# A change to a kernel

A Trainium2 kernel in raw Bass. Each change is traced through the code before it is run; then its result is given, and at the end why.

## The inputs

From the reference program:

~~~python
D_MODEL = 1024
BATCH = 1
SEQ = 512
DEPTH = 1
GDN_HEADS = 8
GDN_DK = 128
GDN_DV = 128
GDN_CONV = 4
CHUNK = 64
SC_WIDTH = D_MODEL
SC_CONV = 3
D_FF_RAW = (8 * D_MODEL + 2) // 3
D_FF = (D_FF_RAW + 255) // 256 * 256
EPS = 1e-6
N_MOD = 6
QK_W = GDN_HEADS * GDN_DK
V_W = GDN_HEADS * GDN_DV
QKV_W = 2 * QK_W + V_W
Q_OFF = 0
K_OFF = Q_OFF + QK_W
V_OFF = K_OFF + QK_W
Z_OFF = V_OFF + V_W
A_OFF = Z_OFF + V_W
BETA_OFF = A_OFF + GDN_HEADS
SCB_OFF = BETA_OFF + GDN_HEADS
SCC_OFF = SCB_OFF + SC_WIDTH
SCX_OFF = SCC_OFF + SC_WIDTH
GA_OFF = SCX_OFF + SC_WIDTH
GB_OFF = GA_OFF + D_MODEL
IN_COLS = GB_OFF + D_MODEL
DEPTH_2 = 2
N_MIXERS = 4
NORM_EPS = 1e-6
ROPE_THETA = 10000.0
HEAD_DIM = 64
NEG_INF = -1e30
POOL_WINDOWS = (2, 4, 8, 16)
POOL_GROUP = D_MODEL // len(POOL_WINDOWS)
DIFF_HEADS = D_MODEL // (2 * HEAD_DIM)
DIFF_SUBLN_EPS = 1e-5
Q_BLOCK = 128
LRU_WIDTH = D_MODEL
LRU_BLOCKS = D_MODEL // HEAD_DIM
LRU_BLOCK_DIM = LRU_WIDTH // LRU_BLOCKS
LRU_CONV = 4
def setup_inputs(seed=0):
    out = dict(first_inputs(seed))
    for name, value in second_inputs(seed + 1).items():
        if name != "x":
            out[name + "_2"] = value
    return out
def setup_inputs(seed=0):
    import zlib
    import numpy as np
    out = dict(_drawn_inputs(seed))
    spreads = {}
    factors = {'norm1_w': 6.455,
     'gdn_norm_w': 64.0,
     'norm2_w': 64.0,
     'diff_lam_q1_2': 4.619,
     'diff_lam_k1_2': 3.298,
     'diff_lam_k2_2': 2.911,
     'ffn_conv_b_2': 4.737,
     'gdn_a_log': 3.138}
    for name, (base, spread) in spreads.items():
        noise = np.random.default_rng([zlib.crc32(name.encode()), seed]).standard_normal(out[name].shape)
        drawn = base * np.exp(spread * noise) if base else spread * noise
        out[name] = jnp.asarray(drawn.astype(out[name].dtype))
    for name, factor in factors.items():
        out[name] = (out[name] * factor).astype(out[name].dtype)
    return out
~~~

## The kernel

This version passes the check below. Parts that the changes do not touch are left out, as marked.

~~~python
from contextlib import ExitStack
import numpy as np
import concourse.bass as bass
from concourse import mybir
F32, F32R, I32 = mybir.dt.float32, mybir.dt.float32r, mybir.dt.int32
ALU = mybir.AluOpType
ACT = mybir.ActivationFunctionType
AX_X = mybir.AxisListType.X
MULT, ADD, SUB = ALU.mult, ALU.add, ALU.subtract
P = 128
T = 512
D = 1024
KD = D // P
NC = T // P
H = 8
FF = 2816
KF = FF // P
UPS = KF // 2
RING = 4
WINDOWS = (2, 4, 8, 16)
EDGE = WINDOWS[-1] // 2
LEVELS = 6
EPS = 1e-6
SUBLN_EPS = 1e-5
LAM_INIT = 0.8 - 0.6 * float(np.exp(-0.3))
Q0, K0, V0, Z0 = 0, D, 2 * D, 3 * D
AB0 = 4 * D
SCB0 = AB0 + 2 * H
SCC0, SCX0 = SCB0 + D, SCB0 + 2 * D
GA0, GB0 = SCB0 + 3 * D, SCB0 + 4 * D
SH1, SC1, G1, SH2, SC2, G2, SHF, SCF = range(0, 64, 8)
V_BADA, V_BADAF, V_N1, V_N2, V_NF, V_C, V_MIX, V_PSC, V_FIN = 0, 48, 64, 72, 80, 88, 96, 112, 120
V_CONV, V_SCONV, V_GNW, V_SUB = 128, 224, 248, 249
V_FCW = (256, 384)
# ... lines 35 to 41 stand in the diff
S_HALF, S_GNW, S_PI2, S_SUB, S_LAM = 0, 1, 2, 3, 4
S_DT = 5
S_MS, S_RSTD, S_KSQ, S_KSS, S_KN = 8, 12, 16, 20, 24
S_EG, S_ELAST, S_ELEFT, S_LEFT, S_OMS, S_ON = 28, 32, 36, 40, 44, 48
S_KB, S_KBEG, S_KDEC, S_G = 52, 56, 60, 64
S_MAX, S_NEG, S_SUM, S_REC, S_L = 16, 20, 24, 28, 32
def constants():
    s, c = np.arange(P)[:, None], np.arange(P)[None, :]
    tile = np.zeros((P, C_COL + 8), np.float32)
# ... lines 51 to 53 left out
    tile[:, C_LOW:C_LOW + P] = np.where(c >= s, 0.0, FORBIDDEN)
    tile[:, C_L1:C_L1 + P] = (s % 2 == 0) & (c == s + 1)
    inv = (np.float32(10000.0) ** (-np.arange(0, 64, 2, dtype=np.float32) / np.float32(64))).astype(np.float32)
# ... lines 57 to 62 stand in the diff
        masks[:, n, :] = (s // (2 * b) == c // (2 * b)) & (s % (2 * b) < b) & (c % (2 * b) >= b)
    t = np.arange(T)
    edges = [w / (np.minimum(t + w // 2, T) - np.maximum(t - w // 2, 0)) for w in WINDOWS]
# ... lines 66 to 68 left out
    def __init__(self, n0, step=0, i=0):
        self.n0, self.step, self.i = n0, step, i
        self.slot, self.raw = n0 % RING, n0 % 2
        self.before = n0 + step * i
        self.loads = n0 // 2 + (step // 2) * i
    def ahead(self):
        return Tile(self.n0 + RING, self.step, self.i)
class Stage:
    def __init__(self, tile0, tiles, base, banks, times):
        self.tile0, self.tiles, self.base, self.banks, self.times = tile0, tiles, base, banks, times
    def tile(self, t, i):
        return Tile(self.tile0 + t, self.tiles, i) if self.times > 1 else Tile(self.tile0 + t)
    def out(self, j, i):
        b = self.banks[j]
        loop = self.banks.count(b) * i if self.times > 1 else 0
        return b, self.base[b] + self.banks[:j].count(b) + loop
    def after_first(self):
        base = [n + self.banks.count(b) for b, n in enumerate(self.base)]
# ... lines 87 to 90 left out
    def stage(self, tiles, banks, times=1):
# ... lines 92 to 97 left out
DVE_STEPS = ["g_col", "kss", "decay_arg", "g_left", "kb", "kb_decay", "lower", "u_pairs", "u0", "q_g", "qk"]
# ... lines 99 to 134 left out
def step(steps, name, h):
    return len(steps) * h + (2 + steps.index(name))
def heads(steps, h):
    return len(steps) * h + 1
def block_kernel(nc, a, out):
    stream = Stream()
    AB = stream.stage(1, [0])
    QKVZ = stream.stage(4, [1, 0, 1, 0])
    HEAD = stream.stage(8, [0, 1] * 4, H - 1)
    LAST = stream.stage(4, [0, 1] * 2)
    GATE_B = stream.stage(4, [0, 1] * 2, 2)
    GATE = stream.stage(8, [0, 1] * 4, 2)
    WO = stream.stage(4, [0, 1, 5, 6], 2)
    UP = [stream.stage(4, [0, 1, 5, 6], UPS)]
    DOWN = [stream.stage(12, [0, 1] * 2, 2)]
    POOLW = stream.stage(2, [0, 1] * 4)
    UP.append(stream.stage(4, [0, 1, 5, 6], UPS))
    DOWN.append(stream.stage(12, [0, 1] * 2, 2))
    ATT_Q = stream.stage(3, [0, 1, 0])
# ... lines 154 to 156 left out
    ATT_WO = stream.stage(1, [0, 1] * 4)
# ... lines 158 to 160 left out
    N_MIX, N_FFN, N_OUT1, N_POOL, N_FFN0, N_ATT, N_FFN1, N_OUT2 = range(8)
    SPLIT_NORMS = (N_MIX, N_FFN, N_FFN0, N_ATT, N_FFN1)
    POOL_SUMS = (N_MIX, N_FFN, N_OUT1, N_ATT, N_OUT2)
    DVE_SUMS = (N_POOL, N_FFN0, N_FFN1)
    SCALED_NORMS = (N_MIX, N_FFN, N_OUT1, N_FFN0, N_ATT, N_FFN1, N_OUT2)
    def split_base(r):
        return KD * SPLIT_NORMS.index(r)
    def scaled_base(r):
        return KD * SCALED_NORMS.index(r)
# ... lines 170 to 174 left out
    with ctx:
# ... lines 176 to 187 left out
        h_hi = sb("h_hi", [P, KD, T], F32R)
        h_lo = sb("h_lo", [P, KD, T], F32R)
        cst = sb("cst", [P, C_COL + 8])
        masks = sb("masks", [P, LEVELS, P])
        vec = sb("vec", [P, 4 * P])
        mod = sb("mod", [P, 64])
        wsc = sb("wsc", [P, 3, KD])
# ... lines 195 to 203 left out
        sq_sum = sb("sq_sum", [P, T])
        sq_tmp = sb("sq_tmp", [P, T])
        tmp = sb("tmp", [P, 6, T])
        wide = place[0]
# ... lines 208 to 213 stand in the diff
        ada0_sum = sb("ada0_sum", [P, 2 * D], at=wide + 18432 + 65536)
        ab_f = sb("ab_f", [P, T], at=wide)
        ab = [sb(f"ab{n}", [P, NC, 2 * H], at=wide + 2048 + 256 * n) for n in range(7)]
# ... lines 217 to 225 left out
        ada_w = sb("ada_w", [P, 2, KD // 2, P], at=work + 2048 * len(names))
# ... lines 227 to 255 left out
        def bank(b):
            return ps[:, b, :]
        def chunks(v):
            return v.rearrange("p (n c) -> p n c", n=NC)
        def part(v, n):
            return v[:, P * n:P * n + P]
# ... lines 262 to 265 left out
        def col4(c):
            return small[:, c:c + NC]
        def dyn(buf, m):
            if isinstance(m, int):
                return buf[:, m]
            return buf[:, bass.ds(m, 1), :].rearrange("p o t -> p (o t)")
        def col(buf, c):
            return buf[:, c:c + 1] if isinstance(c, int) else buf[:, bass.ds(c, 1)]
        def head_cols(tok, c):
            if isinstance(c, int):
                return tok[:, :, c]
            return tok[:, :, bass.ds(c, 1)].rearrange("p n o -> p (n o)")
        def sem(name):
            return ctx.enter_context(nc.semaphore(name))
        w_landed = [sem("w_landed0"), sem("w_landed1")]
        hi_ready, lo_ready = sem("hi_ready"), sem("lo_ready")
        tile_done = sem("tile_done")
        out_used = {b: sem(f"out_used{b}") for b in (0, 1, 5, 6)}
        cst_in, pack_in, x_in, ab_in = sem("cst_in"), sem("pack_in"), sem("x_in"), sem("ab_in")
        ada_in = [sem(f"ada_in{n}") for n in range(4)]
        edges_in, pos_in, lam_in_s, out_done = sem("edges_in"), sem("pos_in"), sem("lam_in_s"), sem("out_done")
        pro_pe, pro_act, pro_dve, pro_pool = sem("pro_pe"), sem("pro_act"), sem("pro_dve"), sem("pro_pool")
        x_even, x_odd = sem("x_even"), sem("x_odd")
        ada0_own, ab_act, ab_dve, ab_pe = sem("ada0_own"), sem("ab_act"), sem("ab_dve"), sem("ab_pe")
# ... lines 290 to 296 stand in the diff
        ada_land = [sem("ada_land0"), sem("ada_land1")]
        ada_own = sem("ada_own")
        sc_split, mixed, mix_hi, mix_lo = sem("sc_split"), sem("mixed"), sem("mix_hi"), sem("mix_lo")
        f_act, f_dve, f_hi, f_lo = sem("f_act"), sem("f_dve"), sem("f_hi"), sem("f_lo")
        pl_dve, pl_pool, pl_hi, pl_lo = sem("pl_dve"), sem("pl_pool"), sem("pl_hi"), sem("pl_lo")
        t_pe, t_dve, t_act, t_pool = sem("t_pe"), sem("t_dve"), sem("t_act"), sem("t_pool")
        rp_pe, rp_act, rp_dve, wo_add = sem("rp_pe"), sem("rp_act"), sem("rp_dve"), sem("wo_add")
        fin_pe, fin_act = sem("fin_pe"), sem("fin_act")
        wo_out, pl_out = sem("wo_out"), sem("pl_out")
        def rows(w):
            return w.rearrange("(k p) c -> p k c", p=P)
        w_in, w_ada, w_ada_f = rows(a["w_in"][0]), rows(a["w_ada"][0]), rows(a["w_ada_f"])
# ... lines 309 to 317 left out
        def double(engine, bufs, n):
            src, dst = bufs[0] if n == 0 else bufs[1 + (n - 1) % 2], bufs[1 + n % 2]
            back, ahead, cut = (1, 0, 1) if n == 0 else (1 << (n - 1), 1 << (n - 1), 1 << n)
            lo, hi = cut, T + 2 * EDGE - cut
# ... lines 322 to 324 left out
        def _(sp):
# ... lines 326 to 367 left out
            for t in range(2):
                tile = POOLW.tile(t, 0)
                sp.wait_ge(lo_ready, tile.before - 1)
                dst = raw[:, tile.raw].rearrange("p (g k e) c -> p (g k) (e c)", g=2, k=2)
# ... lines 372 to 380 left out
            def wo_rows(stage, i, h):
                tile = stage.tile(0, i)
                sp.wait_ge(lo_ready, tile.before - 1)
                sp.dma_start(raw[:, tile.raw], w_ao[bass.ds(h * P, P), :].rearrange("p (m c) -> p m c", c=P))\
                  .then_inc(w_landed[tile.raw], 16)
            for t, which in enumerate((1, 0, 2)):
                load(ATT_0.tile(t, 0), cols(w_qkv, P + which * D))
            with sp.Fori(0, H - 2) as i:
                wo_rows(ATT_H, i, i)
                for t, which in enumerate((1, 0, 2)):
                    load(ATT_H.tile(1 + t, i), cols(w_qkv, i * P + (which * D + 2 * P)))
# ... lines 392 to 397 left out
            sp.wait_ge(out_done, 16 * KD)
        @block.gpsimd
# ... lines 400 to 455 stand in the diff
                    add(w, w, cact[:, 1, 4 * half:4 * half + 4].unsqueeze(2).to_broadcast([P, 4, P]), MULT)
                    add(w[:, 0:2], w[:, 0:2], w[:, 2:4])
                    add(w[:, 0] if half else ada_s[:, j], w[:, 0], w[:, 1])
# ... lines 459 to 465 stand in the diff
                    if n >= 2:
                        pool.wait_ge(g_pe, step(PE_STEPS, f"y{n - 2}", h))
# ... lines 468 to 475 stand in the diff
                nc.gpsimd.tensor_tensor(col4(S_ON), col4(S_OMS), minus_half, ALU.pow).then_inc(g_pool, 1)
# ... lines 477 to 499 stand in the diff
                nc.gpsimd.tensor_tensor(col4(S_ON), col4(S_OMS), minus_half, ALU.pow).then_inc(t_pool, 1)
            def add_projection(stage, i, h):
# ... lines 502 to 507 left out
            with pool.Fori(0, H - 2) as i:
                add_projection(ATT_H, i, i)
                att_head(i + 1)
# ... lines 511 to 517 stand in the diff
            def split(tile):
                if isinstance(tile.before, int) and tile.before >= N_TILES:
                    return
                act.wait_ge(w_landed[tile.raw], 16 * tile.loads + 16)
                if tile.n0 >= RING:
                    act.wait_ge(tile_done, tile.before - 3)
                nc.scalar.activation(w_hi[:, tile.slot], raw[:, tile.raw], ACT.Copy).then_inc(hi_ready, 1)
            def next_tile(stage, t, i):
                tile = stage.tile(t, i)
                split(tile.ahead())
                act.wait_ge(tile_done, tile.before + 1)
                return stage.out(t, i)
# ... lines 530 to 557 stand in the diff
            act.dma_start(cst[:], a["const_tile"]).then_inc(cst_in, 16)
            act.dma_start(masks[:], a["const_masks"]).then_inc(cst_in, 16)
# ... lines 560 to 563 left out
            for first, src in ((V_BADA, by_tile(a["b_ada"][0])), (V_BADAF, by_tile(a["b_ada_f"])),
# ... lines 565 to 572 left out
                act.dma_start(pack[first % P:first % P + src.shape[0], first // P, :], src).then_inc(pack_in, 16)
# ... lines 574 to 576 left out
            for m in range(1, KD, 2):
                act.wait_ge(pro_pe, m + 1)
                nc.scalar.activation(x[:, m], bank(m), ACT.Copy).then_inc(x_odd, 1)
            act.wait_ge(pro_dve, 3)
            nc.scalar.activation(cact[:, 0], vec[:, V_C:V_C + KD], ACT.Tanh, scale=0.5).then_inc(pro_act, 1)
# ... lines 582 to 588 stand in the diff
            act.wait_ge(ab_dve, 1)
            nc.scalar.activation(ab[1][:], ab[0][:], ACT.Abs).then_inc(ab_act, 1)
            act.wait_ge(ab_act, 1)
            nc.scalar.activation(ab[1][:], ab[1][:], ACT.Exp, scale=-1.0).then_inc(ab_act, 1)
            act.wait_ge(ab_in, 32)
            nc.scalar.activation(alog[:], alog[:], ACT.Exp).then_inc(ab_act, 1)
            def conv_tap(stage, t, i, n, hh):
                b, before = stage.out(t, i)
                act.wait_ge(tile_done, stage.tile(t, i).before + 1)
                nc.scalar.activation(conv_bufs[n][:], bank(b), ACT.Copy, scale=col(vec, hh + (V_CONV + 72 + 8 * n)))\
                  .then_inc(cv_act, 1)
            def conv_tanh(stage, t, i, n, hh):
                b, before = stage.out(t, i)
                act.wait_ge(out_used[b], before + 1)
                if not (isinstance(hh, int) and hh == 0 and n == 0):
                    act.wait_ge(cv_dve, 10 * hh + 3 * n)
                nc.scalar.activation(gd["th"][:], conv_bufs[n][:], ACT.Tanh, scale=0.5).then_inc(cv_act, 1)
            def z_tile(stage, t, i, hh):
                b, before = stage.out(t, i)
                act.wait_ge(tile_done, stage.tile(t, i).before + 1)
                nc.scalar.activation(gd["z_g"][:], bank(b), ACT.Copy, scale=small[:, S_GNW:S_GNW + 1]).then_inc(cv_act, 1)
                act.wait_ge(cv_dve, 10 * hh + 9)
                nc.scalar.activation(gd["th"][:], bank(b), ACT.Tanh, scale=0.5).then_inc(out_used[b], 1)
# ... lines 612 to 614 left out
            for n in range(3):
                split(QKVZ.tile(n, 0).ahead())
                conv_tap(QKVZ, n, 0, n, 0)
                conv_tanh(QKVZ, n, 0, n, 0)
            split(QKVZ.tile(3, 0).ahead())
            z_tile(QKVZ, 3, 0, 0)
            def head(stage, i, h):
                more = stage is HEAD
                def ahead(t):
                    split(stage.tile(t, i).ahead())
# ... lines 625 to 673 left out
                nc.scalar.activation(gd["dec"][:], bank(3), ACT.Square).then_inc(g_act, 1)
                if more:
# ... lines 676 to 678 left out
                    nc.scalar.activation(dyn(ga_t, h), bank(b), ACT.Tanh, scale=0.5).then_inc(out_used[b], 1)
                after_dve("o_scale")
                nc.scalar.activation(dyn(og_hi, h), gd["low_d"][:], ACT.Copy).then_inc(g_act, 1)
# ... lines 682 to 686 left out
                else:
                    b, before = next_tile(stage, 3, i)
                    nc.scalar.activation(dyn(ga_t, h), bank(b), ACT.Tanh, scale=0.5).then_inc(out_used[b], 1)
            with act.Fori(0, H - 1) as h:
                head(HEAD, h, h)
            head(LAST, 0, H - 1)
            act.wait_ge(out_used[LAST.out(2, 0)[0]], LAST.out(2, 0)[1] + 1)
            act.wait_ge(g_dve, heads(DVE_STEPS, H))
            nc.scalar.activation(sc_hi[:], sc_out[:], ACT.Copy).then_inc(sc_split, 1)
            act.wait_ge(sc_split, 2)
            with act.Fori(0, 2) as i:
                for t in range(4):
                    b, before = next_tile(GATE_B, t, i)
                    nc.scalar.activation(dyn(gb_t, 4 * i + t), bank(b), ACT.Tanh, scale=0.5).then_inc(out_used[b], 1)
            with act.Fori(0, 2) as i:
                for m in range(4):
                    split(GATE.tile(2 * m, i).ahead())
# ... lines 704 to 712 stand in the diff
                nc.scalar.activation(tmp[:, 1], tmp[:, 0], ACT.Abs).then_inc(rp_act, 1)
                act.wait_ge(rp_act, 2)
                nc.scalar.activation(at["cos"][:], tmp[:, 1], ACT.Sin, bias=small[:, S_PI2:S_PI2 + 1], scale=-1.0)\
                  .then_inc(rp_act, 1)
            def feed_forward(f):
                base = 0 if f == 0 else 2 * UPS + 4 * UPS * (f - 1)
                with act.Fori(0, UPS) as i:
                    for j in range(2):
                        b, before = next_tile(UP[f], 2 * j, i)
                        if f == 0:
                            nc.scalar.activation(tmp[:, j], bank(b), ACT.Tanh, scale=0.5).then_inc(f_act, 1)
                        else:
                            nc.scalar.activation(tmp[:, 2 + j], bank(b), ACT.Identity,
                                                 bias=col(vec, 2 * i + (V_FCB + KF * (f - 1) + j)),
                                                 scale=col(vec, 2 * i + (V_FCW[f - 1] + KF + j))).then_inc(f_act, 1)
                            act.wait_ge(out_used[b], before + 1)
                            nc.scalar.activation(tmp[:, j], tmp[:, 2 + j], ACT.Gelu).then_inc(f_act, 1)
                        split(UP[f].tile(2 * j + 1, i).ahead())
                        b, before = UP[f].out(2 * j + 1, i)
                        act.wait_ge(out_used[b], before + 1)
# ... lines 733 to 747 stand in the diff
                act.wait_ge(pl_dve, POOL_STEP[m // 2])
                nc.scalar.activation(p_hi[:, m], pool_d[:, m], ACT.Copy, scale=col(vec, V_MIX + m)).then_inc(pl_hi, 1)
            for m in range(KD):
                b, before = POOLW.out(m, 0)
                act.wait_ge(out_used[b], before + 1)
                square(N_FFN0, m)
            for t in range(2):
                split(POOLW.tile(t, 0).ahead())
            normed_hi(N_FFN0)
# ... lines 757 to 760 left out
            def rope_tile(stage, t, j, i, n, name):
                tile = stage.tile(t, i)
                split(tile.ahead())
# ... lines 764 to 771 left out
                nc.scalar.activation(at[name][:], at["rot"][:], ACT.Copy).then_inc(rp_act, 1)
# ... lines 773 to 788 left out
            def att_head(stage, i, h, wo, nxt):
                t0, j0 = (1, KD) if wo else (0, 0)
                for q in range(NC):
# ... lines 792 to 796 left out
                    for c in range(2):
                        s = 2 * (q % 2) + c
                        e = nc.scalar.activation(prob[:, q % 2, c], bank(2 + s), ACT.Exp, bias=small[:, S_NEG + s:S_NEG + s + 1],
                                                 scale=0.125, accum_out=small[:, S_SUM + s:S_SUM + s + 1])
# ... lines 801 to 828 left out
            for m in range(KD):
                b, before = ATT_WO.out(m, 0)
                act.wait_ge(out_used[b], before + 1)
                square(N_FFN1, m)
            split(ATT_WO.tile(0, 0).ahead())
            normed_hi(N_FFN1)
# ... lines 835 to 838 left out
        def _(dve):
            def split(tile):
                if isinstance(tile.before, int) and tile.before >= N_TILES:
                    return
                dve.wait_ge(hi_ready, tile.before + 1)
                nc.vector.tensor_tensor(w_lo[:, tile.slot], raw[:, tile.raw], w_hi[:, tile.slot].bitcast(F32), SUB)\
                  .then_inc(lo_ready, 1)
            def next_tile(stage, t, i):
                tile = stage.tile(t, i)
                split(tile.ahead())
# ... lines 849 to 884 stand in the diff
                    dve.wait_ge(n_hi, split_base(r) + m + 1)
                    nc.vector.tensor_tensor(h_lo[:, m], tmp[:, 2 + m % 4], h_hi[:, m].bitcast(F32), SUB).then_inc(h_ready, 1)
                for m in range(KD):
                    if m >= 4:
                        if r == N_OUT2:
                            dve.wait_ge(fin_pe, m - 3)
                        else:
                            dve.wait_ge(h_ready, split_base(r) + m - 3)
                    nc.vector.scalar_tensor_tensor(tmp[:, 2 + m % 4], x[:, m], vec[:, gain + m:gain + m + 1], bank(3), MULT, MULT)\
                      .then_inc(n_ht, 1)
                    if r in SPLIT_NORMS and m:
                        lo(m - 1)
                if r in SPLIT_NORMS:
                    lo(KD - 1)
            nc.vector.memset(raw[:], 0.0).then_inc(pro_dve, 1)
            nc.vector.memset(small[:], 0.0).then_inc(pro_dve, 1)
            for m in range(0, KD, 2):
                dve.wait_ge(pro_pe, m + 1)
                nc.vector.tensor_copy(x[:, m], bank(m)).then_inc(x_even, 1)
# ... lines 904 to 917 left out
            for turn, n in enumerate((0, 2, 3)):
                dve.wait_ge(ada_in[n], 16)
                total = ada0_sum[:, T * n:T * n + T]
                for k in range(KD):
                    src = ada0[:, k, T * n:T * n + T]
                    if k == 0:
                        nc.vector.tensor_scalar(total, src, cact[:, 1, k:k + 1], None, MULT).then_inc(ada0_own, 1)
                    else:
                        dve.wait_ge(ada0_own, KD * turn + k)
                        nc.vector.scalar_tensor_tensor(total, src, cact[:, 1, k:k + 1], total, MULT, ADD).then_inc(ada0_own, 1)
                if turn == 1:
                    mean_squares(N_MIX)
            split(Tile(0))
            split(Tile(1))
            dve.wait_ge(pro_pe, 10)
            nc.vector.tensor_tensor(mod[:, 0:16], bank(1)[:, 0:16], vec[:, V_BADA:V_BADA + 16], ADD).then_inc(pro_dve, 1)
# ... lines 934 to 940 stand in the diff
            b, before = next_tile(AB, 0, 0)
            nc.vector.tensor_scalar(ab_f[0:2 * H], bank(b)[0:2 * H], small[0:2 * H, S_DT:S_DT + 1], None, ADD)\
# ... lines 943 to 997 left out
            for n in range(3):
                split(QKVZ.tile(n, 0).ahead())
                conv_taps(QKVZ, n, 0, n, 0)
                conv_silu(n, 0)
            split(QKVZ.tile(3, 0).ahead())
            z_silu(QKVZ, 3, 0, 0)
            def head(stage, i, h):
                more = stage is HEAD
                scx, scb = (4, 5) if more else (1, 2)
                def ahead(t):
                    split(stage.tile(t, i).ahead())
# ... lines 1009 to 1032 left out
                def own(name):
# ... lines 1034 to 1062 left out
                for n in range(NC):
                    qk = nc.vector.scalar_tensor_tensor(part(gd["qk_t"], n), part(bank(6), n), small[:, S_KN + n:S_KN + n + 1],
# ... lines 1065 to 1162 left out
            with dve.Fori(0, 2) as i:
                for t in range(4):
                    split(GATE_B.tile(t, i).ahead())
# ... lines 1166 to 1181 left out
            with dve.Fori(0, 2) as i:
                for t in range(4):
                    b, before = WO.out(t, i)
                    tile = WO.tile(t, i)
                    xm = dyn(x, 4 * i + t)
# ... lines 1187 to 1205 left out
            def feed_forward(f):
                base = 0 if f == 0 else 2 * UPS + 4 * UPS * (f - 1)
                own = 2 * UPS * (f - 1)
                with dve.Fori(0, UPS) as i:
                    for j in range(2):
# ... lines 1211 to 1227 left out
                        else:
                            dve.wait_ge(f_act, 4 * i + (base + 2 * j + 2))
                            nc.vector.tensor_tensor(gu, tmp[:, j], bank(bu), MULT).then_inc(out_used[bu], 1)
# ... lines 1231 to 1233 left out
                def down(i):
                    for m in range(4):
                        for c in range(2):
                            split(DOWN[f].tile(3 * m + c, i).ahead())
                        last = DOWN[f].tile(3 * m + 2, i)
                        dve.wait_ge(tile_done, last.before + 1)
                        b, before = DOWN[f].out(m, i)
                        xm = dyn(x, 4 * i + m)
                        if f == 0:
                            nc.vector.scalar_tensor_tensor(xm, bank(b), col(mod, 4 * i + (G2 + m)), xm, MULT, ADD)\
                              .then_inc(out_used[b], 1)
                        else:
                            nc.vector.tensor_tensor(xm, xm, bank(b), ADD).then_inc(out_used[b], 1)
                        split(last.ahead())
# ... lines 1248 to 1250 left out
                    down(0)
                    down(1)
# ... lines 1253 to 1259 stand in the diff
            nc.vector.tensor_copy(pos_f[32:33], pos_i[0:1]).then_inc(rp_dve, 1)
            nc.vector.memset(win[0][:], 0.0).then_inc(pl_dve, 1)
            token_factor(N_POOL)
# ... lines 1263 to 1265 left out
            inside = slice(EDGE, EDGE + T)
# ... lines 1267 to 1270 left out
            def less_centre(bufs, group, count):
# ... lines 1272 to 1276 left out
                nc.vector.scalar_tensor_tensor(pool_d[:, 2 * group:2 * group + 2], total[:, :, inside], 1.0 / width,
                                               bufs[0][:, :, inside], MULT, SUB).then_inc(pl_dve, 1)
                assert count + 2 == POOL_STEP[group]
            def pool_lo(group):
                for m in (2 * group, 2 * group + 1):
                    dve.wait_ge(pl_hi, m + 1)
                    nc.vector.scalar_tensor_tensor(p_lo[:, m], pool_d[:, m], vec[:, V_MIX + m:V_MIX + m + 1],
                                                   p_hi[:, m].bitcast(F32), MULT, SUB).then_inc(pl_lo, 1)
# ... lines 1285 to 1296 left out
            dve.wait_ge(n_ht, scaled_base(N_OUT1) + KD)
# ... lines 1298 to 1318 left out
            mixed_in(1)
            pool_lo(last_group)
# ... lines 1321 to 1327 stand in the diff
            feed_forward(1)
            normed_gain(N_ATT, V_MIX + KD)
# ... lines 1330 to 1335 left out
            nc.vector.scalar_tensor_tensor(small[0:1, S_SUM:S_SUM + 1], small[0:1, S_NEG:S_NEG + 1], LAM_INIT,
                                           small[0:1, S_NEG + 1:S_NEG + 2], ADD, SUB).then_inc(rp_dve, 1)
            def rope_tile(stage, t, j, i, n, name):
                split(stage.tile(t, i).ahead())
# ... lines 1340 to 1351 left out
            split(ATT_Q.tile(2, 0).ahead())
            dve.wait_ge(rp_pe, 2)
            nc.vector.tensor_copy(small[:, S_LAM:S_LAM + 1], bank(7)[:, 0:1]).then_inc(t_dve, 1)
            def att_head(stage, i, h, wo, nxt):
                t0, j0 = (1, KD) if wo else (0, 0)
                def own(name):
# ... lines 1358 to 1394 left out
                if wo:
                    split(stage.tile(0, i).ahead())
# ... lines 1397 to 1399 left out
                nc.vector.tensor_scalar(col4(S_OMS), bank(7)[:, 0:NC], SUBLN_EPS, None, ADD).then_inc(t_dve, 1)
# ... lines 1401 to 1405 left out
                nc.vector.tensor_tensor(at["ao_lo"][:], at["o_n"][:], at["ao_hi"][:].bitcast(F32), SUB).then_inc(t_dve, 1)
                if nxt:
                    split(stage.tile(t0 + 2, i).ahead())
            att_head(ATT_0, 0, 0, False, True)
            with dve.Fori(0, H - 2) as i:
# ... lines 1411 to 1413 left out
            for m in range(KD):
# ... lines 1415 to 1418 left out
                    dve.wait_ge(tile_done, ATT_WO.tile(0, 0).before + 1)
                nc.vector.tensor_tensor(x[:, m], x[:, m], bank(b), ADD).then_inc(out_used[b], 1)
# ... lines 1421 to 1427 stand in the diff
            normed_gain(N_OUT2, V_FIN)
        @block.tensor
        def _(pe):
            def open_out(out):
                b, before = out
                if not (isinstance(before, int) and before == 0):
                    pe.wait_ge(out_used[b], before)
                return b
            def term(dst, tile, k, hi, lo, first, last):
                nc.tensor.matmul(dst, w_hi[:, tile.slot, k], hi, start=first, stop=False)
                nc.tensor.matmul(dst, w_hi[:, tile.slot, k], lo, start=False, stop=False)
                return nc.tensor.matmul(dst, w_lo[:, tile.slot, k], hi, start=False, stop=last)
            def quarter(stage, t, j, i, q):
# ... lines 1441 to 1444 left out
                for k in (2 * q, 2 * q + 1):
                    last = term(bank(stage.banks[j]), tile, k, h_hi[:, k], h_lo[:, k], k == 0, k == KD - 1)
                if q == 3:
                    last.then_inc(tile_done, 1)
            def eighth(stage, t, i, k):
# ... lines 1450 to 1453 left out
                last = term(bank(stage.banks[t]), tile, k, h_hi[:, k], h_lo[:, k], k == 0, k == KD - 1)
                if k == KD - 1:
                    last.then_inc(tile_done, 1)
            def product(stage, t, i, hi, lo):
# ... lines 1458 to 1460 left out
                for k in range(KD):
                    last = term(bank(b), tile, k, hi[:, k], lo[:, k], k == 0, k == KD - 1)
                last.then_inc(tile_done, 1)
            def turn(dst, src, n_rows=P):
                return nc.tensor.transpose(dst, src, ident[0:n_rows, 0:n_rows])
            def product_group(outs, hi, lo, ready, together=KD):
# ... lines 1467 to 1471 left out
                for k in range(together):
                    pe.wait_ge(ready[0], ready[1] + k + 1)
                    for tile, b in pairs:
                        last = term(bank(b), tile, k, hi[:, k], lo[:, k], k == 0, k == KD - 1)
                        if k == KD - 1:
                            last.then_inc(tile_done, 1)
                for n, (tile, b) in enumerate(pairs):
                    for k in range(together, KD):
                        if n == 0:
                            pe.wait_ge(ready[0], ready[1] + k + 1)
                        last = term(bank(b), tile, k, hi[:, k], lo[:, k], False, k == KD - 1)
                    if together < KD:
                        last.then_inc(tile_done, 1)
            def rows_of(b, c):
                for n in range(NC):
                    t = turn(part(bank(b), n), small[:, c + n:c + n + 1].to_broadcast([P, P]))
# ... lines 1488 to 1498 stand in the diff
                    sums(r)
                pe.wait_ge(n_pool, r + 1)
                rows_of(3, S_RSTD).then_inc(n_pe, 1)
            pe.wait_ge(x_in, 16)
            pe.wait_ge(cst_in, 32)
            for m in range(KD):
                for n in range(NC):
                    t = turn(part(bank(m), n), x_tok[:, n, P * m:P * m + P])
                t.then_inc(pro_pe, 1)
            pe.wait_ge(pack_in, 16 * 17)
            pe.wait_ge(x_even, 1)
# ... lines 1510 to 1512 left out
            pe.wait_ge(x_odd, 1)
# ... lines 1514 to 1540 left out
            def head(stage, i, h, fills):
# ... lines 1542 to 1637 left out
            def feed_forward(f, r):
# ... lines 1639 to 1644 left out
                with pe.Fori(0, 2) as i:
                    for m in range(4):
                        b = open_out(DOWN[f].out(m, i))
                        for c in range(3):
# ... lines 1649 to 1651 left out
                            for k in range(min(KD, KF - KD * c)):
                                n = KD * c + k
                                last = term(bank(b), tile, k, act_hi[:, n], act_lo[:, n], n == 0, n == KF - 1)
# ... lines 1655 to 1661 left out
            for t in range(2):
                tile = POOLW.tile(t, 0)
                pe.wait_ge(lo_ready, tile.before + 1)
                for j in range(4):
                    group, half = divmod(4 * t + j, 2)
                    b = open_out(POOLW.out(4 * t + j, 0))
                    pe.wait_ge(pl_lo, 2 * group + 2)
                    for k in range(2):
                        n = 2 * group + k
                        last = term(bank(b), tile, 4 * (group % 2) + 2 * k + half, p_hi[:, n], p_lo[:, n], k == 0, k == 1)
# ... lines 1672 to 1680 left out
            def projection(stage, i, h, ms):
# ... lines 1682 to 1685 left out
                for m in ms:
                    b = open_out(stage.out(m, i))
                    last = term(bank(b), tile, m, at["ao_hi"][:], at["ao_lo"][:], True, True)
# ... lines 1689 to 1762 left out
    arrays.update(const_tile=tile, const_masks=masks, const_edges=edges)
# ... lines 1764 to 1769 left out
~~~

## The check

Each version is built for the chip and then run in the instruction-level simulator with its race detector on. The run must end, and the outputs must be finite and agree with the reference within bounds. A version can fail by a data race, a semaphore race, a deadlock, NaN or inf, wrong values, a read of memory that it has not written, or a refusal by the build. The simulator fills memory that was never written with NaN and refuses most reads of bytes that still belong to an earlier tile.

## Change 1, to the kernel above

~~~diff
--- before.py
+++ after.py
@@ -35,7 +35,7 @@
 V_FCB, V_FFN = 322, 366
 PACK_ROWS = (128, 122, 126, 66)
 C_ID, C_ONE, C_LOW, C_L1, C_UP, C_COL = 0, P, 2 * P, 3 * P, 4 * P, 5 * P
-C_FREQ, C_SIGN, C_MEAN, C_ZERO = C_COL, C_COL + 1, C_COL + 2, C_COL + 4
+C_FREQ, C_SIGN, C_MEAN, C_INVD, C_ZERO = C_COL, C_COL + 1, C_COL + 2, C_COL + 3, C_COL + 4
 TWO_PI = (6.28125, 0.0019350051879882812, 3.0199157663e-07)
 FORBIDDEN = -1e4
 MAGIC = 12582912.0
@@ -57,6 +57,7 @@
     tile[:, C_FREQ] = np.tile(inv, 4)
     tile[:, C_SIGN] = np.where(np.arange(P) % 64 < 32, -1.0, 1.0)
     tile[:, C_MEAN] = 1.0 / P
+    tile[:, C_INVD] = 1.0 / D
     masks = np.zeros((P, LEVELS, P), np.float32)
     for n in range(LEVELS):
         b = 2 << n
@@ -208,6 +209,7 @@
         end = nc.sbuf_usable_end // 64 * 64
         ident, ones = cst[:, C_ID:C_ID + P], cst[:, C_ONE:C_ONE + P]
         one_col = cst[:, C_ONE:C_ONE + 1]
+        inv_d_col = cst[:, C_INVD:C_INVD + 1]
         x_tok = sb("x_tok", [P, NC, D], at=wide)
         pack = sb("pack", [P, 4, P], at=wide + 16384)
         ada0 = sb("ada0", [P, KD, 2 * D], at=wide + 18432)
@@ -290,7 +292,7 @@
         mod_ready = sem("mod_ready")
         sq_own, sq_done = sem("sq_own"), sem("sq_done")
         fsq_act, fsq_add = sem("fsq_act"), sem("fsq_add")
-        n_pe, n_dve, n_pool = sem("n_pe"), sem("n_dve"), sem("n_pool")
+        n_pe, n_dve, n_pool, sq_last = sem("n_pe"), sem("n_dve"), sem("n_pool"), sem("sq_last")
         n_t, n_ht, n_hi, h_ready = sem("n_t"), sem("n_ht"), sem("n_hi"), sem("h_ready")
         g_pe, g_dve, g_act, g_pool = sem("g_pe"), sem("g_dve"), sem("g_act"), sem("g_pool")
         cv_act, cv_dve, sc_dve = sem("cv_act"), sem("cv_dve"), sem("sc_dve")
@@ -400,56 +402,42 @@
         def _(pool):
             minus_half = small[:, S_HALF:S_HALF + 1].to_broadcast([P, NC])
             done = {"own": 0, "sum": 0}
-            def clear_sum():
-                nc.gpsimd.memset(sq_sum[:], 0.0).then_inc(sq_own, 1)
-                done["own"] += 1
-                pool.wait_ge(sq_own, done["own"])
-            def add_square(xm, own, summed):
-                if not (isinstance(summed, int) and summed == 0):
-                    pool.wait_ge(sq_done, summed)
-                nc.gpsimd.tensor_tensor(sq_tmp[:], xm, xm, MULT).then_inc(sq_own, 1)
-                pool.wait_ge(sq_own, own + 1)
-                nc.gpsimd.tensor_tensor(sq_sum[:], sq_sum[:], sq_tmp[:], ADD).then_inc(sq_done, 1)
-            def sum_in_loop(stage):
-                clear_sum()
-                with pool.Fori(0, 2) as i:
-                    for m in range(4):
-                        b, before = stage.out(m, i)
-                        pool.wait_ge(out_used[b], before + 1)
-                        add_square(dyn(x, 4 * i + m), 4 * i + (done["own"] + m), 4 * i + (done["sum"] + m))
-                done["own"] += KD
-                done["sum"] += KD
-            def sum_flat(ready):
-                clear_sum()
-                for m in range(KD):
-                    ready(m)
-                    add_square(x[:, m], done["own"], done["sum"])
+            def add_square(m):
+                if m == 0:
+                    nc.gpsimd.tensor_tensor(sq_sum[:], x[:, m], x[:, m], MULT).then_inc(sq_done, 1)
+                else:
+                    pool.wait_ge(sq_done, done["sum"])
+                    nc.gpsimd.tensor_tensor(sq_tmp[:], x[:, m], x[:, m], MULT).then_inc(sq_own, 1)
                     done["own"] += 1
-                    done["sum"] += 1
+                    pool.wait_ge(sq_own, done["own"])
+                    nc.gpsimd.tensor_tensor(sq_sum[:], sq_sum[:], sq_tmp[:], ADD).then_inc(sq_done, 1)
+                done["sum"] += 1
             def factor(r):
                 pool.wait_ge(n_dve, r + 1)
                 nc.gpsimd.tensor_tensor(col4(S_RSTD), col4(S_MS), minus_half, ALU.pow).then_inc(n_pool, 1)
+            def sum_seven(stage):
+                for m in range(KD - 1):
+                    b, before = stage.out(m % 4, m // 4)
+                    pool.wait_ge(out_used[b], before + 1)
+                    add_square(m)
             pool.wait_ge(pro_dve, 2)
             nc.gpsimd.memset(small[:, S_HALF:S_HALF + 1], -0.5).then_inc(pro_pool, 1)
             pool.wait_ge(pro_pool, 1)
-            sum_flat(lambda m: pool.wait_ge(x_odd if m % 2 else x_even, m // 2 + 1))
+            for m in range(KD):
+                pool.wait_ge(x_odd if m % 2 else x_even, m // 2 + 1)
+                add_square(m)
             factor(N_MIX)
-            def head(h):
+            def ada_load(h, j, half):
+                ks = slice(4 * half, 4 * half + 4)
+                src = w_ada[:, ks, bass.ds(h * (4 * P) + (2 * D + j * P), P)] if j < 4 else \
+                    w_ada_f[:, ks, bass.ds(h * (2 * P) + (j - 4) * P, P)]
+                nc.gpsimd.dma_start(ada_w[:, half], src).then_inc(ada_land[half], 16)
+            def head(h, more):
                 own = [42 * h + 1]
-                def ada_load(j, half):
-                    ks = slice(4 * half, 4 * half + 4)
-                    src = w_ada[:, ks, bass.ds(h * (4 * P) + (2 * D + j * P), P)] if j < 4 else \
-                        w_ada_f[:, ks, bass.ds(h * (2 * P) + (j - 4) * P, P)]
-                    nc.gpsimd.dma_start(ada_w[:, half], src).then_inc(ada_land[half], 16)
                 def add(dst, a, b, op=ADD):
                     nc.gpsimd.tensor_tensor(dst, a, b, op).then_inc(ada_own, 1)
                     own[0] += 1
                     pool.wait_ge(ada_own, own[0])
-                pool.wait_ge(ada_own, own[0])
-                ada_load(0, 0)
-                ada_load(0, 1)
-                pool.wait_ge(g_dve, step(DVE_STEPS, "kss", h))
-                nc.gpsimd.tensor_tensor(col4(S_KN), col4(S_KSS), minus_half, ALU.pow).then_inc(g_pool, 1)
                 def modulation(j, half):
                     w = ada_w[:, half]
                     pool.wait_ge(ada_land[half], 96 * h + 16 * (j + 1))
@@ -459,7 +447,13 @@
                     if half:
                         add(ada_s[:, j], ada_s[:, j], w[:, 0])
                     if j < 5:
-                        ada_load(j + 1, half)
+                        ada_load(h, j + 1, half)
+                    elif more:
+                        ada_load(h + 1, 0, half)
+                modulation(0, 0)
+                pool.wait_ge(g_dve, step(DVE_STEPS, "kss", h))
+                nc.gpsimd.tensor_tensor(col4(S_KN), col4(S_KSS), minus_half, ALU.pow).then_inc(g_pool, 1)
+                modulation(0, 1)
                 pool.wait_ge(g_pe, heads(PE_STEPS, h))
                 pool.wait_ge(g_dve, step(DVE_STEPS, "lower", h))
                 for n in range(LEVELS):
@@ -468,8 +462,8 @@
                     nc.gpsimd.tensor_tensor(chunks(low_part[n % 2][:]), chunks(gd["low"][:]), every(masks[:, n]), MULT)\
                       .then_inc(g_pool, 1)
                     if n >= 1:
-                        modulation((n - 1) // 2, (n - 1) % 2)
-                for n in range(LEVELS - 1, 12):
+                        modulation((n + 1) // 2, (n + 1) % 2)
+                for n in range(LEVELS + 1, 12):
                     modulation(n // 2, n % 2)
                 pool.sem_inc(g_pool, 1)
                 pool.wait_ge(g_dve, step(DVE_STEPS, "o_mean", h))
@@ -477,23 +471,25 @@
             pool.wait_ge(ab_dve, AB_LINKS)
             pool.sem_inc(g_pool, 1)
             pool.sem_inc(ada_own, 1)
+            for half in range(2):
+                ada_load(0, 0, half)
             with pool.Fori(0, H - 1) as h:
-                head(h)
-            head(H - 1)
+                head(h, True)
+            head(H - 1, False)
             pool.wait_ge(mixed, KD)
             pool.wait_ge(mix_lo, KD)
-            sum_in_loop(WO)
+            sum_seven(WO)
             factor(N_FFN)
-            sum_in_loop(DOWN[0])
+            sum_seven(DOWN[0])
             factor(N_OUT1)
+            factor(N_POOL)
             nc.gpsimd.memset(win_l[0][:], 0.0).then_inc(pl_pool, 1)
-            factor(N_POOL)
             pool.wait_ge(pl_dve, POOL_NORMED)
             for n in range(len(WINDOWS)):
                 pool.wait_ge(pl_pool, n + 1)
                 double(nc.gpsimd, win_l, n).then_inc(pl_pool, 1)
             factor(N_FFN0)
-            sum_in_loop(DOWN[1])
+            sum_seven(DOWN[1])
             factor(N_ATT)
             def att_head(h):
                 pool.wait_ge(t_dve, step(ATT_DVE, "mean", h))
@@ -511,7 +507,7 @@
             add_projection(ATT_7, 0, H - 2)
             att_head(H - 1)
             factor(N_FFN1)
-            sum_in_loop(DOWN[2])
+            sum_seven(DOWN[2])
             factor(N_OUT2)
         @block.scalar
         def _(act):
@@ -530,28 +526,29 @@
             def normed(r, scale, shift):
                 base = scaled_base(r)
                 for m in range(KD):
-                    act.wait_ge(n_t, base + m + 1)
-                    dst = x[:, m] if r == N_OUT1 else tmp[:, 2 + m % 2]
-                    if m >= 2 and r in SPLIT_NORMS:
-                        act.wait_ge(h_ready, split_base(r) + m - 1)
-                    nc.scalar.activation(dst, tmp[:, m % 2], ACT.Identity, bias=shift(m), scale=scale(m)).then_inc(n_ht, 1)
-                    if r in SPLIT_NORMS:
-                        act.wait_ge(n_ht, base + m + 1)
-                        nc.scalar.activation(h_hi[:, m], dst, ACT.Copy).then_inc(n_hi, 1)
-                    if r == N_OUT1 and m:
+                    act.wait_ge(n_t, m + 1)
+                    nc.scalar.activation(x[:, m], tmp[:, m % 2], ACT.Identity, bias=shift(m), scale=scale(m)).then_inc(n_ht, 1)
+                    if m:
                         act.wait_ge(n_ht, base + m)
                         square(N_POOL, m - 1)
-                if r == N_OUT1:
-                    act.wait_ge(n_ht, base + KD)
-                    square(N_POOL, KD - 1)
+                act.wait_ge(n_ht, base + KD)
+                square(N_POOL, KD - 1)
+            def shifted_hi(r, shift):
+                for m in range(KD):
+                    act.wait_ge(n_ht, scaled_base(r) + m + 1)
+                    nc.scalar.activation(h_hi[:, m], tmp[:, 2 + m % 4], ACT.Identity, bias=shift(m)).then_inc(n_hi, 1)
             def normed_hi(r):
                 for m in range(KD):
                     act.wait_ge(n_ht, scaled_base(r) + m + 1)
                     nc.scalar.activation(h_hi[:, m], tmp[:, 2 + m % 4], ACT.Copy).then_inc(n_hi, 1)
             def square(r, m):
                 if m >= 4:
-                    act.wait_ge(fsq_add, (KD - 1) * DVE_SUMS.index(r) + max(1, m - 4))
+                    act.wait_ge(fsq_add, (KD - 2) * DVE_SUMS.index(r) + max(1, m - 4))
                 nc.scalar.activation(tmp[:, 2 + m % 4], x[:, m], ACT.Square).then_inc(fsq_act, 1)
+            def square_last(stage):
+                b, before = stage.out(3, 1)
+                act.wait_ge(out_used[b], before + 1)
+                nc.scalar.activation(tmp[:, 5], x[:, KD - 1], ACT.Square).then_inc(sq_last, 1)
             def output(m):
                 act.wait_ge(fin_pe, m + 1)
                 nc.scalar.activation(o_tok[:, :, P * m:P * m + P], chunks(bank(4 + m % 2)), ACT.Copy).then_inc(fin_act, 1)
@@ -582,7 +579,7 @@
             split(Tile(0))
             split(Tile(1))
             act.wait_ge(mod_ready, 1)
-            normed(N_MIX, lambda m: col(wsc[:, 0], m), lambda m: col(mod, SH1 + m))
+            shifted_hi(N_MIX, lambda m: col(mod, SH1 + m))
             split(Tile(2))
             split(Tile(3))
             split(AB.tile(0, 0).ahead())
@@ -704,9 +701,10 @@
                     split(GATE.tile(2 * m + 1, i).ahead())
                     act.wait_ge(mixed, 4 * i + (m + 1))
                     nc.scalar.activation(dyn(h_hi, 4 * i + m), dyn(ga_t, 4 * i + m), ACT.Copy).then_inc(mix_hi, 1)
-            with act.Fori(0, 2) as i:
-                for t in range(4):
-                    split(WO.tile(t, i).ahead())
+            for n in range(KD):
+                if n == KD - 1:
+                    square_last(WO)
+                split(WO.tile(n % 4, n // 4).ahead())
             def rope_tables():
                 act.wait_ge(rp_dve, 8)
                 nc.scalar.activation(at["sin"][:], tmp[:, 0], ACT.Sin).then_inc(rp_act, 1)
@@ -733,15 +731,12 @@
                         nc.scalar.activation(dyn(act_hi, 2 * i + j), tmp[:, 4 + j], ACT.Copy).then_inc(f_hi, 1)
                 if f == 1:
                     rope_tables()
-                if f == 2:
-                    for n in range(24):
-                        split(DOWN[f].tile(n % 12, n // 12).ahead())
-                else:
-                    with act.Fori(0, 2) as i:
-                        for t in range(12):
-                            split(DOWN[f].tile(t, i).ahead())
+                for n in range(24):
+                    if n == 23:
+                        square_last(DOWN[f])
+                    split(DOWN[f].tile(n % 12, n // 12).ahead())
             act.wait_ge(mod_ready, 2)
-            normed(N_FFN, lambda m: col(wsc[:, 1], m), lambda m: col(mod, SH2 + m))
+            shifted_hi(N_FFN, lambda m: col(mod, SH2 + m))
             feed_forward(0)
             normed(N_OUT1, lambda m: col(wsc[:, 2], m), lambda m: col(mod, SHF + m))
             for m in range(KD):
@@ -849,36 +844,40 @@
                 dve.wait_ge(tile_done, tile.before + 1)
                 return stage.out(t, i)
             def add_square(r, m):
-                base = (KD - 1) * DVE_SUMS.index(r)
+                base = (KD - 2) * DVE_SUMS.index(r)
                 dve.wait_ge(fsq_act, KD * DVE_SUMS.index(r) + m + 1)
                 if m > 1:
                     dve.wait_ge(fsq_add, base + m - 1)
                 nc.vector.tensor_tensor(sq_sum[:], tmp[:, 2] if m == 1 else sq_sum[:], tmp[:, 2 + m % 4], ADD).then_inc(fsq_add, 1)
             def mean_squares(r):
                 dve.wait_ge(n_pe, 2 * r + 1)
-                nc.vector.tensor_scalar(col4(S_MS), bank(2)[:, 0:NC], 1.0 / D, EPS, MULT, ADD).then_inc(n_dve, 1)
+                nc.vector.tensor_scalar(col4(S_MS), bank(2)[:, 0:NC], EPS, None, ADD).then_inc(n_dve, 1)
             def token_factor(r):
                 if r != N_MIX:
                     mean_squares(r)
                 dve.wait_ge(n_pe, 2 * r + 2)
-            def lo_part(r, m):
-                dve.wait_ge(n_hi, split_base(r) + m + 1)
-                nc.vector.tensor_tensor(h_lo[:, m], tmp[:, 2 + m % 2], h_hi[:, m].bitcast(F32), SUB).then_inc(h_ready, 1)
             def normed(r):
                 token_factor(r)
                 for m in range(KD):
                     if m >= 2:
                         dve.wait_ge(n_ht, scaled_base(r) + m - 1)
                     nc.vector.tensor_tensor(tmp[:, m % 2], x[:, m], bank(3), MULT).then_inc(n_t, 1)
-                    if r in SPLIT_NORMS and m:
-                        lo_part(r, m - 1)
-                    if r == N_OUT1 and m >= 3:
+                    if m >= 3:
                         add_square(N_POOL, m - 2)
-                if r == N_OUT1:
-                    add_square(N_POOL, KD - 2)
-                    add_square(N_POOL, KD - 1)
-                if r in SPLIT_NORMS:
-                    lo_part(r, KD - 1)
+                add_square(N_POOL, KD - 2)
+            def normed_shift(r, scale, shift):
+                token_factor(r)
+                def lo(m):
+                    dve.wait_ge(n_hi, split_base(r) + m + 1)
+                    nc.vector.scalar_tensor_tensor(h_lo[:, m], tmp[:, 2 + m % 4], shift(m), h_hi[:, m].bitcast(F32), ADD, SUB)\
+                      .then_inc(h_ready, 1)
+                for m in range(KD):
+                    if m >= 4:
+                        dve.wait_ge(h_ready, split_base(r) + m - 3)
+                    nc.vector.scalar_tensor_tensor(tmp[:, 2 + m % 4], x[:, m], scale(m), bank(3), MULT, MULT).then_inc(n_ht, 1)
+                    if m:
+                        lo(m - 1)
+                lo(KD - 1)
             def normed_gain(r, gain):
                 token_factor(r)
                 def lo(m):
@@ -934,7 +933,8 @@
             dve.wait_ge(pro_dve, 6)
             nc.vector.scalar_tensor_tensor(wsc[:, 0], mod[:, SC1:SC1 + KD], 1.0, vec[:, V_N1:V_N1 + KD], ADD, MULT)\
               .then_inc(mod_ready, 1)
-            normed(N_MIX)
+            dve.wait_ge(mod_ready, 1)
+            normed_shift(N_MIX, lambda m: col(wsc[:, 0], m), lambda m: col(mod, SH1 + m))
             split(Tile(2))
             split(Tile(3))
             dve.wait_ge(ab_in, 32)
@@ -1253,7 +1253,7 @@
                 else:
                     with dve.Fori(0, 2) as i:
                         down(i)
-            normed(N_FFN)
+            normed_shift(N_FFN, lambda m: col(wsc[:, 1], m), lambda m: col(mod, SH2 + m))
             feed_forward(0)
             normed(N_OUT1)
             dve.wait_ge(pos_in, 16)
@@ -1321,7 +1321,6 @@
             mixed_in(2)
             mixed_in(3)
             add_square(N_FFN0, KD - 2)
-            add_square(N_FFN0, KD - 1)
             for t in range(2):
                 split(POOLW.tile(t, 0).ahead())
             normed_gain(N_FFN0, V_FFN)
@@ -1421,7 +1420,6 @@
                 if m >= 3:
                     add_square(N_FFN1, m - 2)
             add_square(N_FFN1, KD - 2)
-            add_square(N_FFN1, KD - 1)
             split(ATT_WO.tile(0, 0).ahead())
             normed_gain(N_FFN1, V_FFN + KD)
             feed_forward(2)
@@ -1488,11 +1486,19 @@
                 return t
             def sums(r):
                 if r in POOL_SUMS:
-                    pe.wait_ge(sq_done, KD * (POOL_SUMS.index(r) + 1))
+                    pe.wait_ge(sq_done, KD + (KD - 1) * POOL_SUMS.index(r))
                 else:
-                    pe.wait_ge(fsq_add, (KD - 1) * (DVE_SUMS.index(r) + 1))
+                    pe.wait_ge(fsq_add, (KD - 2) * (DVE_SUMS.index(r) + 1))
+                last = r == N_MIX
                 for n in range(NC):
-                    s = nc.tensor.matmul(bank(2)[:, n:n + 1], part(sq_sum, n), one_col, start=True, stop=True)
+                    s = nc.tensor.matmul(bank(2)[:, n:n + 1], part(sq_sum, n), inv_d_col, start=n == 0, stop=last, skip_group_check=True)
+                if not last:
+                    if r in POOL_SUMS:
+                        pe.wait_ge(sq_last, POOL_SUMS.index(r))
+                    else:
+                        pe.wait_ge(fsq_act, KD * (DVE_SUMS.index(r) + 1))
+                    for n in range(NC):
+                        s = nc.tensor.matmul(bank(2)[:, n:n + 1], part(tmp[:, 5], n), inv_d_col, start=False, stop=True, skip_group_check=True)
                 s.then_inc(n_pe, 1)
             def norm(r):
                 if r != N_MIX:
~~~

### Trace

1. The hunks, in order.
 - Constants: `C_INVD = C_COL + 3` is filled with `1.0 / D`, with a view `inv_d_col`. New semaphore `sq_last`.
 - Pool: `add_square(m)` without a memset; `sum_seven` covers m = 0..6; `ada_load` moves out of `head`, prefetches head h+1, and `modulation(0, 0)` and `(0, 1)` move to the head's start. The `win_l[0]` memset goes behind `factor(N_POOL)`.
 - ACT: `normed` serves N_OUT1 only; `shifted_hi`; `square_last` into `tmp[:, 5]`; the WO and DOWN splits are unrolled.
 - DVE: KD-2 adds per DVE sum; `mean_squares` adds EPS only; `normed_shift` for N_MIX and N_FFN.
 - PE: `sums` accumulates in bank 2 in two rounds.

2. Constant. The tile has `C_COL + 8` columns, and C_COL..C_COL+2 and C_COL+4 were named, so column 3 is free. PE reads it after `pe.wait_ge(cst_in, 32)`. 1/1024 is exact, so `EPS, None, ADD` gives the same mean plus EPS.

3. Bank 2 flags. Does starting only at n=0 lose a column? Output is [128, 1], so `start` at n=0 clears the written bits of the whole bank on all four quadrants. Columns 1..3 find clear bits and overwrite; the second round, `start=False`, finds all four set and adds. This is the PSUM page's first idiom in the Trainium skill: `first_mm` once per bank, disjoint columns. N_MIX has one round over all eight squares. The values close.

4. Pool counts. N_MIX makes 8 `sq_done`, each `sum_seven` makes 7: 8, 15, 22, 29, 36. PE waits `KD + (KD - 1) * index`: the same for index 0..4. `sq_last` goes 1, 2, 3, 4 over WO, DOWN 0, 1, 2, and PE waits index 1..4. At m=1 Pool waits `sq_done` at the running total, which covers both the sum to be read and the last read of `sq_tmp`. At m=0 `sq_sum` is overwritten with no wait: is the previous reader done? Before each `sum_seven` after WO stands a `factor(r)` waiting n_dve r+1, which follows DVE's wait on n_pe 2r+1, attached to PE's last read. For WO it is `factor(N_MIX)`. This covers the DVE-built sums too.

5. DVE sums. Adds are m = 1..6, count 6 per round. N_POOL: trips m=3..7 add 1..5, then `add_square(N_POOL, KD - 2)`. Square 4 overwrites `tmp[:, 2]`, read by add 1, wait `max(1, 0)`=1; square 6 overwrites `tmp[:, 4]`, wait 2; square 7 overwrites `tmp[:, 5]`, wait 3. Square 7 stays in slot 2+3=5, which PE reads after fsq_act 8·(index+1). ACT at trip m=5 needs fsq_add 1, which DVE makes at trip 3 after fsq_act 2, made by ACT at its trip 2. No cycle.

6. `square_last`. `DOWN.out(3, 1)` is bank 1, base+1+2; `WO.out(3, 1)` is bank 6, base+1. Both are ints naming the add into `x[:, 7]`. Can ACT block its own producer? For DOWN, DVE at m=3, i=1 splits the followers of tiles 9 and 10 (n=21, 22), already split by ACT, waits `tile_done`, adds, and only then calls `split(last.ahead())`, n=23. No cycle. For WO the add's place relative to the split is left out; the bound `tile` and the absence of `next_tile` do not show a split first.

7. `tmp[:, 5]` neighbours. Feed-forward writes `tmp[:, 4 + j]` before DOWN; DVE waits for the `f_hi` of ACT's copies out of it, and that wait and DVE's own accesses precede its DOWN adds, whose `out_used` ACT waits for in `square_last`. The next overwrites, by `normed_shift` or by N_POOL's square 3, follow DVE's n_pe 2r+2, after PE's read. Closed.

8. `normed_shift`. `tmp[:, 2 + m % 4] = x * scale * bank(3)` has one PSUM input. ACT makes h_hi = tmp + shift; `lo` makes (tmp + shift) - h_hi. At m=4 slot 2 is reused after h_ready of m=0, which itself waited n_hi. n_ht still makes 8 per scaled norm; n_t is now only N_OUT1's, and `n_t, m + 1` fits. Is `wsc[:, 1]` visible to DVE without a mod_ready wait? N_MIX has `dve.wait_ge(mod_ready, 1)`; for N_FFN none is printed. Its writer is left out. If it is DVE, any earlier write precedes the instruction that raises n_dve, and the route n_dve, Pool, n_pool, PE, n_pe 2r+2 returns to DVE before the read. Closed for a DVE writer.

9. Modulation order. Levels n=1..5 run indices 2..6, then range(7, 12): with 0 and 1, all twelve once. Adds per head stay 6·(3+4)=42, matching `42 * h + 1`. Each half has 6 loads per head; load j=0 for head h+1 follows the waited last add on that half, so `96 * h + 16 * (j + 1)` still fits. The last head has `more` False. g_pool increments keep their order.

10. `ada_s` reuse. `modulation(0, 0)` ends by writing `ada_s[:, 0]`. Formerly all `ada_s` writes stood behind `pool.wait_ge(g_pe, heads(PE_STEPS, h))`. Now for h=1 the write follows only Pool's wait on DVE's "o_mean" of head 0. Has PE read head 0's `ada_s` by then? `pool.sem_inc(g_pool, 1)` announces `ada_s` before that wait. If PE's reading comes no later than the matmul whose increment DVE waits for before o_mean, PE's program-order completion of matmuls makes o_mean imply it; if it comes after that matmul, o_mean does not order the two accesses. PE's head and PE_STEPS are left out, so this remains open.

11. `win_l` memset. It now follows `factor(N_POOL)`. That factor needs token_factor(N_POOL), which on DVE follows only a `win[0]` memset and the printed copy, neither waiting on pl_pool. `double` for n=0 still waits pl_pool 1. Closed as far as printed.

12. Weighing. Counts, written bits, slots and wait cycles agree. The riskiest new access whose closing line is printed is ACT's write of `tmp[:, 5]`, closed by `act.wait_ge(out_used[b], before + 1)` before it and DVE's n_pe wait after PE's read. The remaining exposure is `ada_s[:, 0]` at the head's start, a data race only if PE reads it after the step feeding o_mean. No printed line shows that, so a pass is forecast with that reservation.

Verdict before the run: it passes the check (chance of passing: 66 in 100).

### Result

The version passed the check. It also gave the right result on a Trainium2 chip.

## Why change 1 passed

A near version failed with a data race:

~~~text
RaceCondition: Single-core race (core 0)
READ(wsc_59) without proper synchronization with prior op WRITE(wsc_59) which is DVE instruction #44, but this READ is only synchronized with DVE instructions through #43.
Prior Instruction I-3355 : DVE TensorScalarPtr wait:S[pro_dve]>=6 out=[dt.float32@wsc_59_set:[[24, 128], [1, 8]]] in=[dt.float32@mod_58_set+8:[[64, 128], [1, 8]], 1, dt.float32@vec_57_set+64:[[512, 128], [1, 8]]] op0=AluOpType.add reverse0=False op1=AluOpType.mult reverse1=False apply_transpose=False is_tensor_scalar_addr=False is_scalar_tensor_tensor=True is_tensor_tensor_scan=False negate_second_output=False  update:S[mod_ready]++1
[cut]
~~~

From that version to this one:

~~~diff
--- before.py
+++ after.py
@@ -527,5 +527,5 @@
                 base = scaled_base(r)
                 for m in range(KD):
-                    act.wait_ge(n_t, base + m + 1)
+                    act.wait_ge(n_t, m + 1)
                     nc.scalar.activation(x[:, m], tmp[:, m % 2], ACT.Identity, bias=shift(m), scale=scale(m)).then_inc(n_ht, 1)
                     if m:
@@ -934,4 +934,5 @@
             nc.vector.scalar_tensor_tensor(wsc[:, 0], mod[:, SC1:SC1 + KD], 1.0, vec[:, V_N1:V_N1 + KD], ADD, MULT)\
               .then_inc(mod_ready, 1)
+            dve.wait_ge(mod_ready, 1)
             normed_shift(N_MIX, lambda m: col(wsc[:, 0], m), lambda m: col(mod, SH1 + m))
             split(Tile(2))
~~~

The easiest break is a DVE read of DVE's own fresh result. `wsc[:, 0]` was formerly a scale for ACT, behind `act.wait_ge(mod_ready, 1)`. `normed_shift` makes DVE itself read it: `scale(m)` is `col(wsc[:, 0], m)`, in almost the next DVE instruction after the write. For N_MIX `token_factor` skips `mean_squares`, already called before this write, and only waits on `n_pe`, which says nothing of this write.

`dve.wait_ge(mod_ready, 1)` keeps it right: the write raises `mod_ready` on completion.

The near version lacks that line. It differs in one more line: its ACT `normed` waits `n_t` at `base + m + 1`. With base 8·2 = 16 for N_OUT1 and only 8 increments of `n_t` left, that wait could not be met. The message does not report this second fault. The message names `wsc_59`, written by DVE instruction #44 (I-3355, `update:S[mod_ready]++1`), and says the read is synchronized only through #43. The printed part does not name the reader; it is likely the m = 0 `scalar_tensor_tensor` of `normed_shift`.

The rule is in the message and in the Trainium skill (VectorE page): consecutive Vector instructions do not order a read after a write, and a [P, 1] scalar operand was measured stale without a semaphore. The passing version ran right on a chip; no chip run of the near version is shown.

The trace in hindsight. The forecast was right. Step 8 decided it by asking whether `wsc` is visible to DVE and quoting `dve.wait_ge(mod_ready, 1)` for N_MIX. It also checked `n_t, m + 1`, the other line in which the near version differs. Step 12 ranked `tmp[:, 5]` as the riskiest access; the near version broke at the `wsc` read instead. Step 7 is incomplete: N_ATT and N_OUT2 next overwrite that slot in `normed_gain`, which also calls `token_factor`, so its closure stands. The counts of steps 4, 5, 6 and 9 recount the same. Left-out lines carried the writer of `wsc[:, 1]` in step 8, the WO order in step 6 and PE's use of `ada_s` in step 10; the pass settles these for the simulator only.

To carry over. When a change moves an operand's use from ACT to DVE, and DVE also writes that operand, check that before the read DVE has its own wait that covers the write (on the write's semaphore, or at the end of a route back to DVE as in step 8) or an explicit drain.
